# A change to a kernel

A Trainium2 kernel in raw Bass. Each change is traced through the code before it is run; then its result is given, and at the end why.

## The inputs

From the reference program:

~~~python
D_MODEL = 2048
BATCH = 1
SEQ = 1024
DEPTH = 2
DEC_BATCH = 8
DEC_SEQ = 1
PAST_LEN = 8192
PAGE_SIZE = 128
N_A_LAYERS = DEPTH // 2
N_B_LAYERS = DEPTH - N_A_LAYERS
LRU_WIDTH = D_MODEL
LRU_BLOCKS = 8
LRU_BLOCK_W = LRU_WIDTH // LRU_BLOCKS
CONV_W = 4
LRU_C = 8.0
HEAD_DIM = 64
N_Q_HEADS = D_MODEL // HEAD_DIM
N_KV_HEADS = 8
GROUP = N_Q_HEADS // N_KV_HEADS
ATT_WIDTH = N_Q_HEADS * HEAD_DIM
KV_WIDTH = N_KV_HEADS * HEAD_DIM
WINDOW = 128
BLOCK = WINDOW
N_BUCKETS = 32
MAX_DISTANCE = 128
RMS_EPS = 1e-6
NEG_INF = -1e30
kernel_name = "yoco_rglru_swa_sink_decoder_step"
_drawn_inputs = setup_inputs
def setup_inputs(seed: int = 0) -> dict:
    key = jax.random.key(seed)
    ks = jax.random.split(key, 32)
    def nrm(k, shape, scale):
        return jax.random.normal(k, shape, jnp.float32) * scale
    win_rows = min(WINDOW, PAST_LEN)
    u = jax.random.uniform(ks[10], (N_A_LAYERS, LRU_WIDTH), jnp.float32, 0.9, 0.999)
    s = u ** (1.0 / LRU_C)
    a_lambda = jnp.log(s) - jnp.log1p(-s)
    return {
        "x_prompt": nrm(ks[0], (BATCH, SEQ, D_MODEL), 1.0),
        "x_sample": nrm(ks[1], (DEC_BATCH, DEC_SEQ, D_MODEL), 1.0),
        "state_conv": nrm(ks[2], (N_A_LAYERS, DEC_BATCH, CONV_W - 1, LRU_WIDTH), 1.0),
        "state_h": nrm(ks[3], (N_A_LAYERS, DEC_BATCH, LRU_WIDTH), 0.5),
        "cache_k": nrm(ks[4], (DEC_BATCH, win_rows, N_KV_HEADS, HEAD_DIM), 1.0),
        "cache_v": nrm(ks[5], (DEC_BATCH, win_rows, N_KV_HEADS, HEAD_DIM), 1.0),
        "a_norm_pre": 1.0 + nrm(ks[6], (N_A_LAYERS, D_MODEL), 0.05),
        "a_norm_post": 1.0 + nrm(ks[7], (N_A_LAYERS, D_MODEL), 0.05),
        "a_w_in": nrm(ks[8], (N_A_LAYERS, D_MODEL, 2 * LRU_WIDTH), D_MODEL ** -0.5),
        "a_conv_w": nrm(ks[9], (N_A_LAYERS, CONV_W, LRU_WIDTH), CONV_W ** -0.5),
        "a_conv_b": nrm(ks[11], (N_A_LAYERS, LRU_WIDTH), 0.02),
        "a_w_r": nrm(ks[12], (N_A_LAYERS, LRU_BLOCKS, LRU_BLOCK_W, LRU_BLOCK_W), LRU_BLOCK_W ** -0.5),
        "a_b_r": nrm(ks[13], (N_A_LAYERS, LRU_WIDTH), 0.02),
        "a_w_i": nrm(ks[14], (N_A_LAYERS, LRU_BLOCKS, LRU_BLOCK_W, LRU_BLOCK_W), LRU_BLOCK_W ** -0.5),
        "a_b_i": nrm(ks[15], (N_A_LAYERS, LRU_WIDTH), 0.02),
        "a_lambda": a_lambda,
        "a_w_out": nrm(ks[16], (N_A_LAYERS, LRU_WIDTH, D_MODEL), LRU_WIDTH ** -0.5),
        "kv_norm": 1.0 + nrm(ks[17], (D_MODEL,), 0.05),
        "w_kv": nrm(ks[18], (D_MODEL, 2 * KV_WIDTH), D_MODEL ** -0.5),
        "b_norm_pre": 1.0 + nrm(ks[19], (N_B_LAYERS, D_MODEL), 0.05),
        "b_norm_post": 1.0 + nrm(ks[20], (N_B_LAYERS, D_MODEL), 0.05),
        "b_w_qg": nrm(ks[21], (N_B_LAYERS, D_MODEL, 2 * ATT_WIDTH), D_MODEL ** -0.5),
        "b_sinks": nrm(ks[22], (N_B_LAYERS, N_Q_HEADS), 1.0),
        "b_w_out": nrm(ks[23], (N_B_LAYERS, ATT_WIDTH, D_MODEL), ATT_WIDTH ** -0.5),
        "rel_bias_table": nrm(ks[24], (N_BUCKETS, N_Q_HEADS), 0.5),
    }
def setup_inputs(seed=0):
    import zlib
    import numpy as np
    out = dict(_drawn_inputs(seed))
    spreads = {}
    factors = {'a_b_r': 8.0, 'a_b_i': 7.35, 'b_sinks': 7.483}
    for name, (base, spread) in spreads.items():
        noise = np.random.default_rng([zlib.crc32(name.encode()), seed]).standard_normal(out[name].shape)
        drawn = base * np.exp(spread * noise) if base else spread * noise
        out[name] = __import__('jax').numpy.asarray(drawn.astype(out[name].dtype))
    for name, factor in factors.items():
        out[name] = (out[name] * factor).astype(out[name].dtype)
    return out
~~~

## The kernel

This version passes the check below. Parts that the changes do not touch are left out, as marked.

~~~python
from contextlib import ExitStack
import concourse.bass as bass
import concourse.mybir as mybir
import numpy as np
F32 = mybir.dt.float32
F32R = mybir.dt.float32r
ALU = mybir.AluOpType
ACT = mybir.ActivationFunctionType
AXX = mybir.AxisListType.X
P = 128
D = 2048
SEQ = 1024
NB = 8
NT = SEQ + NB
GROUPS = 3
TG = NT // GROUPS
KT = D // P
QK = 4
NQ = KT // QK
BLK = 128
NBLK = SEQ // BLK
# ... lines 22 to 28 left out
EPS = 1e-6
# ... lines 30 to 33 left out
R_GPRE, R_GPOST, R_CW, R_CB, R_BR, R_BI, R_LAM, R_GKV, R_BPRE, R_BPOST, R_SC, R_SH = 0, 1, 2, 6, 7, 8, 9, 10, 11, 12, 13, 37
NROW = R_SH + NB
NOC = 20
# ... lines 37 to 55 left out
def program(nc, t, ctx):
    def sb(name, shape, dt=F32, where=ctx):
        return where.enter_context(nc.sbuf_tensor(name, shape, dt))
# ... lines 59 to 69 left out
    land = xsp[:, :, :, :].bitcast(F32)
    wsp = sb("wsp", [P, NQ, 2, QK, P], F32R)
    raw = sb("raw", [P, NQ, QK, P])
    rstd = sb("rstd", [P, NT])
    prm = sb("prm", [P, KT, NROW])
# ... lines 75 to 78 left out
    ident = sb("ident", [P, P])
    ones = sb("ones", [P, P])
    warm = sb("warm", [P, 3])
# ... lines 82 to 107 left out
    acc = sb("acc", [P, NT], where=z)
    stg = sb("stg", [P, 4, 2, NT], where=z)
    rows = sb("rows", [NOC, D], where=z)
# ... lines 111 to 124 left out
    qz = sb("qz", [P, NB * 72], where=z)
# ... lines 126 to 128 left out
    fin = stg[:, 2:4].rearrange("p a b n -> p (a b n)")
# ... lines 130 to 133 left out
    ps = ctx.enter_context(nc.psum_tensor("ps", [P, 8, 512], F32))
    SETS = (0, 3)
    OC_BANKS = (2, 5, 6, 7)
    FIRST = [(c, kq) for pair in ((0, 1), (2,), (3,)) for c in ((1, 0, 2) if pair == (3,) else (0, 2, 1)) for kq in pair]
    FIRST_BANK = (0, 3, 6)
    FIRST_DONE = [max(n for n, (c, _) in enumerate(FIRST) if c == m) + 1 for m in range(3)]
    X0, X1 = 6, 7
    S = {n: sem(n) for n in (
        "held const_in par_in tab_in x_in0 x_in1 x_in2 x_turned par_turned x_staged x_squared x_hi x_lo xt_out0 xt_out1 "
        "dve_step act_step bias_mm bias_sb bias_out blk_out root_in root_done diag diag_mm rstd_ready tab_ready raw0 "
        "raw1 raw2 raw3 w_gained w_hi w_split w_used psum_read ri_done r_read i_read i_turned cv_ready conv_hi conv_lo "
        "gs_ready gt_ready w_ready root y_ready y_out0 y_out1 o_sq o_out0 o_out1 acc_ready norm_mm land_in0 land_in1 "
# ... lines 146 to 152 stand in the diff
    CREDIT = NQ
    Q_O1 = 16 * A_ITERS
    Q_O1B = Q_O1 + 64
    Q_B = Q_O1B + 64
    Q_O2 = Q_B + 160
    Q_O2B = Q_O2 + 64
    RAW_O1B = [n * A_ITERS + KT for n in (4, 4, 5, 5)]
    RAW_O2B = [n + KT + 10 * B_ITERS + KT for n in RAW_O1B]
    Q_END = Q_O2B + 64
    C_O1, C_B, C_O2 = Q_O1 // NQ, Q_B // NQ, Q_O2 // NQ
# ... lines 163 to 165 left out
    W_O2 = W_B + 160
    W_O2B = W_O2 + 64
    RA, RB = 640, NT - 640
    HALF = RA // 2
    HEAD, TAIL = ((0, HALF), (HALF, HALF)), ((RA, RB),)
    A_COLS = tuple((g * TG, TG) for g in range(GROUPS))
    B_COLS = HEAD + TAIL
# ... lines 173 to 178 stand in the diff
        eng.wait_ge(s, v)
        eng.sem_inc(S["held"], 1)
    def chunk_done(eng, c):
        eng.wait_ge(S["w_used"], c * NQ + NQ + CREDIT)
    class Chain:
        def __init__(self, eng, s, base=0, per=0, i=0):
            self.eng, self.s, self.base, self.per, self.i, self.n = eng, s, base, per, i, 0
        def step(self, op):
            op.then_inc(self.s, 1)
            self.n += 1
        def wait(self):
            self.eng.wait_ge(self.s, self.i * self.per + (self.base + self.n))
        def link(self, op):
            self.step(op)
            self.wait()
# ... lines 194 to 209 left out
    def _(sp):
        sp.dma_start(ident[:], t["ident"]).then_inc(S["const_in"], 16)
# ... lines 212 to 225 left out
        for n in range(9):
            slot = n % 3
# ... lines 228 to 234 left out
            if n < 8:
                sp.dma_start(xr[:, slot, :], t["x_prompt"][0, n * P:(n + 1) * P, :]).then_inc(S[f"x_in{slot}"], 16)
            else:
                sp.dma_start(xr[0:NB, slot, :], xs).then_inc(S[f"x_in{slot}"], 16)
        sp.dma_start(t["sample_conv"][0, :, 0:2, :], t["state_conv"][0, :, 1:3, :]).then_inc(S["state_out"], 16)
        def quarter(slot, src, split_before):
            sp.wait_ge(S["w_split"], split_before + 1 + CREDIT)
            sp.dma_start(raw[:, slot, :, :], src).then_inc(RAW[slot], 16)
# ... lines 243 to 245 left out
        def lands(kq, used, stored, srcs, n=QK):
# ... lines 247 to 249 left out
            for half, src, cols in srcs:
                sp.dma_start(land[:, kq * QK:kq * QK + n, half, 0:cols],
                             src[kq * QK:kq * QK + n, :, 0:cols].rearrange("k p n -> p k n")).then_inc(LAND[kq], 16)
        def a_loads(i, first):
# ... lines 254 to 259 left out
            for slot, w in ((0, w_r), (1, w_i)):
                sp.wait_ge(S["w_split"], b + 2 * NQ + slot + 1 + CREDIT)
                sp.dma_start(raw[:, slot, :, :].rearrange("p a b -> p (a b)").rearrange("p (k c) -> p k c", k=2),
                             w[bass.ds(i, 1)].rearrange("o p k c -> p (o k) c")).then_inc(RAW[slot], 16)
# ... lines 264 to 284 left out
        for kq in range(NQ):
# ... lines 286 to 288 left out
            for half, src in ((1, x_t), (0, o_t)):
                sp.dma_start(land[:, kq * QK:kq * QK + QK, half, RA:NT], src[kq * QK:kq * QK + QK, :, RA:NT].rearrange("k p n -> p k n"))\
                    .then_inc(LAND[kq], 16)
        def group(i, first):
            b = i * 40 + W_B
            for c, (what, j) in enumerate(B_CHUNKS):
                if what == "q":
                    sp.wait_ge(S["b_used"], i * 4 + j + 1)
                    sp.dma_start(bb[:, j % 2, :, :], bias_blk[bass.ds(i * 8 + j * 2, 2)].rearrange("h q k -> q h k"))\
                        .then_inc(S[f"b_in{j % 2}"], 16)
                if c == 5:
                    if not first:
                        sp.wait_ge(S["smp_dve"], i * 3 - 2)
                    for r0, n, j0 in ((1, P - 1, BLK), (0, 1, 2 * BLK - 1)):
                        sp.dma_start(sbias[:, r0:r0 + n], bias_row[bass.ds(i * NB, NB), j0:j0 + n]
                                     .rearrange("(o h) n -> o h n", o=1).to_broadcast([NB, NB, n]), allow_slow_non_contiguous=True).then_inc(S["smp_b_in"], 16)
# ... lines 305 to 323 left out
                chunk(w_ob, i * 256 + m * P, i * 8 + m * NQ + W_O2)
        with sp.Fori(0, O_ITERS) as i:
            for m in range(2):
                chunk(w_ob, i * 256 + m * P, i * 8 + m * NQ + W_O2B)
        for kq in range(NQ):
            sp.wait_ge(S["fin_turned"], kq * QK + QK)
            for m in range(2):
                sp.wait_ge(S[f"o_out{m}"], 16 + 16 * (3 * O_ITERS + kq * 2 + 2))
# ... lines 332 to 341 stand in the diff
    @block.gpsimd
    def _(pool):
        pool.sem_inc(S["w_split"], CREDIT)
        pool.memset(ones[:], 1.0).then_inc(S["ones_ready"], 1)
        def split(slot, loads, free, count, gain, k0, also=None, gained=None):
            hold(pool, RAW[slot], loads * 16)
            hold(pool, S["w_used"], free + 1 + CREDIT)
            if also is not None:
                hold(pool, S["ri_done"], also + 1)
            hi, lo, w = wsp[:, slot, 0], wsp[:, slot, 1], raw[:, slot]
            if gain is None:
                pool.tensor_copy(hi, w).then_inc(S["w_hi"], 1)
                hold(pool, S["w_hi"], count)
                pool.tensor_tensor(lo, w, hi.bitcast(F32), ALU.subtract).then_inc(S["w_split"], 1)
                return
            for k in range(QK):
                op = pool.tensor_scalar(w[:, k], w[:, k], prm[:, k0 + k, gain:gain + 1], 1.0, ALU.mult, ALU.mult)
            op.then_inc(S["w_gained"], 1)
            hold(pool, S["w_gained"], gained)
            for k in range(QK):
                op = pool.tensor_scalar(hi[:, k], w[:, k], 1.0, 1.0, ALU.mult, ALU.mult)
            op.then_inc(S["w_hi"], 1)
            hold(pool, S["w_hi"], count)
            pool.tensor_tensor(lo, w, hi.bitcast(F32), ALU.subtract).then_inc(S["w_split"], 1)
# ... lines 366 to 376 left out
        def out_phase(loads, qb, own):
            with pool.Fori(0, O_ITERS) as i:
                for m in range(2):
                    for j in range(NQ):
                        split(j, i * 2 + m + 1 + loads[j], i * 8 + m * NQ + j - NQ + qb, i * 8 + m * NQ + j + 1 + own, None, 0)
        def low_parts(done):
            with pool.Fori(0, O_ITERS) as i:
                for m in range(2):
                    for j in range(NQ):
                        hold(pool, S["w_hi2"], i * 8 + m * NQ + j + 1 + done)
# ... lines 387 to 391 left out
        loads = [n + 2 * KT for n in loads]
        def group(i, chunks):
            for c in chunks:
                for j in range(NQ):
                    split(j, i * NBC + c + 1 + loads[j], i * 40 + c * NQ + j - NQ + Q_B, i * 40 + c * NQ + j + 1 + W_O1B,
                          R_GKV if c < 2 else R_BPRE, j * QK, gained=i * 40 + c * NQ + j + 1)
        with pool.Fori(0, B_ITERS) as i:
            group(i, range(NBC))
# ... lines 400 to 405 stand in the diff
        pe.sem_inc(S["ri_done"], 1)
        pe.wait_ge(S["const_in"], 16)
        pe.wait_ge(S["par_in"], 16 * 12)
        for k in range(KT):
            op = pe.transpose(ps[:, X0 + k // 8, (k % 8) * NROW:(k % 8 + 1) * NROW], xr[0:NROW, 2, k * P:(k + 1) * P],
                              ident[0:NROW, 0:NROW])
        op.then_inc(S["x_turned"], 1)
        pe.wait_ge(S["par_turned"], 2)
        def turn_x(n):
            w = P if n < 8 else NB
            pe.wait_ge(S[f"x_in{n % 3}"], 16 * (n // 3 + 1))
            for j in range(NQ):
                if n >= 1:
                    pe.wait_ge(S["x_staged"], (n - 1) * NQ + j + 1)
                for k in range(QK):
                    op = pe.transpose(ps[:, 4 + j, k * P:k * P + w],
                                      xr[0:w, n % 3, (j * QK + k) * P:(j * QK + k + 1) * P], ident[0:w, 0:w])
# ... lines 423 to 437 left out
        def token_rms():
            pe.wait_ge(S["ones_ready"], 1)
            for n in range(9):
# ... lines 441 to 443 left out
                pe.matmul(out, ones[0:w, :], dg[0:w, n % 2, 0:w], start=True, stop=True).then_inc(S["diag_mm"], 1)
        def gemm(c, w0, which, ready, parts=None, slots=range(NQ), order=range(NQ),
                 scored=None, cols=A_COLS):
            b0 = SETS[which]
# ... lines 448 to 451 left out
            pe.wait_ge(S["psum_read"], c + 1)
# ... lines 453 to 511 left out
        def first_chunks(c_base, w_base, ready, third_free):
            for n, (c, kq) in enumerate(FIRST):
                if kq == 0 and c < 2:
                    pe.wait_ge(S["psum_read"], c_base + c + 1)
# ... lines 516 to 527 left out
        def out_chunk(c, w0, which, cols):
            b0 = SETS[which]
            pe.wait_ge(S["psum_read"], c + 1)
# ... lines 531 to 539 left out
        def range_sum(count, cols, bank):
            pe.wait_ge(S["acc_ready"], count)
            for g, (at, w) in enumerate(cols):
                op = pe.matmul(ps[:, bank + g, 0:w], ones[:], acc[:, at:at + w], start=True, stop=True)
            op.then_inc(S["norm_mm"], 1)
# ... lines 545 to 550 left out
        pe.wait_ge(S["psum_read"], C_O1 + 5)
# ... lines 552 to 564 left out
        def opening():
# ... lines 566 to 573 left out
            pe.wait_ge(S["psum_read"], C_B + 1)
            pe.wait_ge(S["x1_lo"], KT)
# ... lines 576 to 580 left out
            for j in range(NQ):
# ... lines 582 to 585 left out
                pe.wait_ge(S["x1_lo"], KT + j * QK + QK)
                products(j, (2,)).then_inc(S["w_used"], 1)
        def scores(i, j, b, bank):
            n = i * 32 + j * NBLK + b
            pe.wait_ge(S["s_read"], n + 1)
            if b == 0:
                pe.wait_ge(S["psum_read"], i * NBC + Q_CHUNK[j] + C_B + 3)
# ... lines 593 to 621 left out
        def turn_kv(i):
            pe.wait_ge(S["psum_read"], i * NBC + C_B + 4)
# ... lines 624 to 631 left out
        def sample_turn(i):
            pe.wait_ge(S["o_read"], i * 32 + 33)
            pe.wait_ge(S["pt_lo"], i * 32 + 33)
            pe.wait_ge(S["smp_k_in"], i * 32 + 32)
            for b in range(NB):
                op = pe.transpose(ps[:, X0 + b // 4, (b % 4) * P:(b % 4 + 1) * P], kcv[:, b, :], ident[:])
            op.then_inc(S["smp_pe"], 1)
        def sample_scores(i):
            pe.wait_ge(S["smp_q"], i * 4 + 4)
            pe.wait_ge(S["smp_act"], i * 4 + 2)
            for b in range(NB):
                op = pe.matmul(ps[0:HD, X0, 0:P], qz[:, b * HD:(b + 1) * HD], kst[:, b, :], start=(b == 0), stop=(b == NB - 1))
            op.then_inc(S["smp_pe"], 1)
        def sample_probs(i):
            hold(pe, S["smp_dve"], i * 3 + 2)
            pe.transpose(ps[:, X0, P:P + HD], sp_, ident[0:HD, 0:HD]).then_inc(S["smp_pe"], 1)
        def sample_mix(i):
            pe.wait_ge(S["smp_act"], i * 4 + 4)
            pe.wait_ge(S["smp_v_in"], i * 32 + 32)
            for b in range(NB):
                op = pe.matmul(ps[:, X1, b * NB:(b + 1) * NB], kcv[:, b, :], spT[:, b * NB:(b + 1) * NB], start=True, stop=True)
            op.then_inc(S["smp_pe"], 1)
        def body(i, first):
# ... lines 655 to 664 left out
            for j, c in enumerate(ATT_AT):
                for b in range(NBLK):
                    at(c * 8 + b + 2, lambda j=j, b=b: turn(i, j, b))
            for j, c in enumerate(ATT_AT):
                bank = SETS[(c + 1) % 2]
                for b in range(NBLK):
                    at(c * 8 + b, lambda j=j, b=b, bank=bank: scores(i, j, b, bank))
            for c in range(NBC):
# ... lines 673 to 676 left out
                if c - 1 in ATT_AT:
                    scored = i * 32 + ATT_AT.index(c - 1) * NBLK + NBLK + 1
                if c == 3:
                    pe.wait_ge(S["kv_ready"], i + 1)
                gemm(i * NBC + c + C_B, i * 40 + c * NQ + W_B, c % 2, None, parts[c], scored=scored, cols=B_COLS)
            sample_mix(i)
        body(0, True)
        with pe.Fori(1, B_ITERS) as i:
            body(i, False)
        def final_turn(k, n):
# ... lines 687 to 698 stand in the diff
        first_chunks(C_O2, W_O2, KT, samples_read)
        out_chunk(3 + C_O2, 3 * NQ + W_O2, 1, HEAD)
        with pe.Fori(2, O_ITERS) as i:
            for m in range(2):
                out_chunk(i * 2 + m + C_O2, i * 8 + m * NQ + W_O2, m, HEAD)
        for m in range(KT):
            out_chunk(m + KT + C_O2, m * NQ + W_O2B, m % 2, TAIL)
            if m == 0:
                range_sum(4, HEAD, X0)
# ... lines 708 to 716 stand in the diff
            act.sem_inc(S[f"x1_out{s}"], 16)
        for n in ("o_out0", "o_out1", "y_out0", "y_out1", "yb_out0", "yb_out1", "fin_out0", "fin_out1"):
            act.sem_inc(S[n], 16)
        act.sem_inc(S["kv_out"], 64)
        act.sem_inc(S["pt_ready"], 1)
        act.sem_inc(S["pt_lo"], 1)
        act.sem_inc(S["r_read"], 1)
        act.sem_inc(S["fin_sb"], 2)
        act.wait_ge(S["x_turned"], 1)
        for n in range(2):
            act.activation(prm[:, n * 8:n * 8 + 8, :].rearrange("p a b -> p (a b)"), ps[:, X0 + n, 0:8 * NROW], ACT.Copy)\
                .then_inc(S["par_turned"], 1)
        act.wait_ge(S["root_in"], 1)
        act.activation(spt[:, 1, :], spt[:, 0, :], ACT.Exp, scale=-1.0).then_inc(S["root_done"], 1)
        for n in range(9):
            w = P if n < 8 else NB
# ... lines 733 to 746 left out
        act.dma_start(bias_row[:, :], rstd[0:NH, 0:BW]).then_inc(S["bias_out"], 16)
# ... lines 748 to 751 left out
        act.activation(sxs[:, 1, 0:8], sxs[:, 0, 0:8], ACT.Sqrt).then_inc(S["root_done"], 1)
        act.activation(sxs[0:NB, 1, 8:9], sxs[0:NB, 0, 8:9], ACT.Sqrt).then_inc(S["root_done"], 1)
        def conv_hi(i, g):
            act.activation(csp[:, g % 2, 0, :, :], cv[:, :, grp(g)], ACT.Copy).then_inc(S["conv_hi"], 1)
# ... lines 756 to 760 left out
        def restage(loaded, cols, quarters, tiles=QK):
            for kq in quarters:
                act.wait_ge(LAND[kq], loaded)
                for k in range(kq * QK, kq * QK + tiles):
                    act.activation(xsp[:, k, 0, 0:cols], land[:, k, 1, 0:cols], ACT.Copy).then_inc(S["stage_hi"], 1)
        A_STEPS = 12
        def recurrent(i, last):
# ... lines 768 to 772 left out
            for g in range(GROUPS):
                for m in range(2):
# ... lines 775 to 778 left out
                    act.activation(hm, ps[:, X0, 0:TG], ACT.Tanh, bias=hbr[:, bass.ds(k, 1)], scale=0.5).then_inc(S["r_read"], 1)
# ... lines 780 to 793 left out
            act.activation(h[:, :, :], h[:, :, :], ACT.Sqrt).then_inc(S["root"], 1)
# ... lines 795 to 797 left out
            if last:
# ... lines 799 to 801 left out
                for m in range(2):
                    act.wait_ge(S["y_ready"], i * 2 + m + 1)
                    act.activation(xsp[:, KT - 2 + m, 0, :], (gs[:], g1)[m], ACT.Copy).then_inc(S["stage_hi"], 1)
# ... lines 805 to 811 left out
        def split_hi(loads, q0, m, j):
            act.wait_ge(RAW[j], 16 * (loads[j] + m + 1))
            act.wait_ge(S["w_used"], m * NQ + j - NQ + q0 + 1 + CREDIT)
            act.activation(wsp[:, j, 0], raw[:, j], ACT.Copy).then_inc(S["w_hi2"], 1)
        def out_read(c_base, done, c, cols, first=None):
            slot = c % 2
# ... lines 818 to 823 left out
            act.wait_ge(S[f"o_out{slot}"], (c + done) // 2 * 16 + 16)
            act.wait_ge(S["o_sq"], c + done + 1)
# ... lines 826 to 828 left out
            op.then_inc(S["psum_read"], 1)
            act.wait_ge(S["psum_read"], c + c_base + 3)
            at, w = cols[0][0], sum(w for _, w in cols)
            act.dma_start(o_t[row, :, at:at + w], stg[:, slot, 0, at:at + w]).then_inc(S[f"o_out{slot}"], 16)
        def first_pass(c_base, done, lo):
            with act.Fori(lo, O_ITERS - 1) as i:
                for m in range(2):
# ... lines 836 to 838 left out
                    act.wait_ge(S["o_sq"], c + done + 1)
# ... lines 840 to 842 left out
                    op.then_inc(S["psum_read"], 1)
                    act.wait_ge(S["psum_read"], c + c_base + 3)
                    act.dma_start(o_t[bass.ds(c, 1), :, 0:RA].rearrange("o p n -> (o p) n"), stg[:, m, 0, 0:RA]).then_inc(S[f"o_out{m}"], 16)
        def head_loads(kq, done, x):
            for m in range(2):
                act.wait_ge(S[f"o_out{m}"], 16 + 16 * (done // 2 + kq * 2 + 2))
            for half, src in ((0, o_t), (1, x)):
                act.dma_start(land[:, kq * QK:kq * QK + QK, half, 0:RA], src[kq * QK:kq * QK + QK, :, 0:RA].rearrange("k p n -> p k n"))\
                    .then_inc(LAND[kq], 16)
        def roots(done, places):
            for n, r in enumerate(places):
                act.wait_ge(S["root_in"], done + n + 1)
                act.activation(r, r, ACT.Sqrt).then_inc(S["root_done"], 1)
        def x1_tile(k, n):
# ... lines 857 to 859 left out
            act.activation(xsp[:, k, 0, at:at + w], x1, ACT.Copy).then_inc(S["x1_hi"], 1)
            if n < KT:
                if k >= 2:
                    act.wait_ge(S["x1_acc"], k - 1)
                act.activation(fin[:, (4 + k % 2) * RA:(5 + k % 2) * RA], x1, ACT.Square).then_inc(S["x1_sq"], 1)
            else:
                if k >= 4:
                    act.wait_ge(S["x1_sum"], k - 3)
                act.activation(stg[:, k // 2 % 2, k % 2, 0:w], x1, ACT.Square).then_inc(S["x1_sq"], 1)
# ... lines 869 to 877 left out
        act.dma_start(t["prompt_conv"][0, 0], rows[0:3, :]).then_inc(S["state_out"], 16)
        act.dma_start(t["sample_conv"][0, :, 2, :], rows[3:11, :]).then_inc(S["state_out"], 16)
        act.dma_start(t["prompt_h"][0], rows[11:12, :]).then_inc(S["state_out"], 16)
        act.dma_start(t["sample_h"][0], rows[12:20, :]).then_inc(S["state_out"], 16)
# ... lines 882 to 911 left out
        def keys_values(i):
            act.wait_ge(S["psum_read"], i * NBC + C_B + 3)
# ... lines 914 to 919 left out
            act.activation(kvo[:, 0, :], ps[:, X1, 3 * P:4 * P], ACT.Copy).then_inc(S["v_hi"], 1)
            act.activation(ol[HD:HD + NB, 0:P], ps[0:NB, 3, 0:P], ACT.Copy)
            act.activation(kvo[:, 1, :], ps[:, 3, P:2 * P], ACT.Copy)
            act.activation(ol[HD:HD + NB, P:2 * P], ps[0:NB, 3, 2 * P:3 * P], ACT.Copy).then_inc(S["kv_ready"], 1)
# ... lines 924 to 927 left out
            act.dma_start(sk[:, col], ol[HD:HD + NB, P:2 * P]).then_inc(S["kv_out"], 16)
            act.dma_start(sv[:, col], ol[HD:HD + NB, 0:P]).then_inc(S["kv_out"], 16)
# ... lines 930 to 938 left out
        def turned(i, j, b):
# ... lines 940 to 944 left out
            else:
                act.activation(pt[:, :, :].rearrange("p h c -> p (h c)"), ps[:, X0, :], ACT.Copy).then_inc(S["pt_ready"], 1)
        def output_low(i, j, b):
            act.wait_ge(S["o_done"], i * 32 + j * NBLK + b + 1)
            act.activation(ol[0:HD, :], ps[HD:P, X1, 0:2 * BLK], ACT.Copy).then_inc(S["o_low"], 1)
# ... lines 950 to 957 left out
        def sample_keys(i):
            act.wait_ge(S["s_read"], i * 32 + 33)
            act.dma_start(kcv, ck[:, :, bass.ds(i * P, P)]).then_inc(S["smp_k_in"], 16)
        def sample_new_key(i):
            act.wait_ge(S["smp_k_in"], i * 32 + 16)
            act.wait_ge(S["kv_out"], i * 64 + 128)
            act.dma_start(kcv[0:1, :, :], skn[:, :, bass.ds(i * P, P)]).then_inc(S["smp_k_in"], 16)
        def sample_turned(i):
            act.wait_ge(S["smp_pe"], i * 4 + 1)
            act.dma_start(kcv, cv_[:, :, bass.ds(i * P, P)]).then_inc(S["smp_v_in"], 16)
            for n in range(2):
                act.activation(kst[:, n * 4:n * 4 + 4, :].rearrange("p a b -> p (a b)"), ps[:, X0 + n, :], ACT.Copy)\
                    .then_inc(S["smp_act"], 1)
        def sample_new_value(i):
            act.wait_ge(S["smp_v_in"], i * 32 + 16)
            act.dma_start(kcv[0:1, :, :], svn[:, :, bass.ds(i * P, P)]).then_inc(S["smp_v_in"], 16)
        def sample_exp(i):
            act.wait_ge(S["smp_dve"], i * 3 + 1)
            act.activation(sx[:, 3:4], sx[:, 2:3], ACT.Exp)
            act.activation(sp_, sp_, ACT.Exp, bias=sx[:, 1:2], accum_out=sx[:, 4:5]).then_inc(S["smp_act"], 1)
        def sample_probs(i):
            act.wait_ge(S["smp_pe"], i * 4 + 3)
            act.activation(spT, ps[:, X0, P:P + HD], ACT.Copy).then_inc(S["smp_act"], 1)
        def attention(i, last):
# ... lines 982 to 994 left out
            if last:
                for kq, at in enumerate((79.5, 81, 83)):
# ... lines 997 to 1001 left out
        def last_tiles(i):
            act.wait_ge(S["w_used"], Q_O2 + CREDIT)
            for j in (2, 3):
                act.wait_ge(S["y_ready"], i * 4 + j + 1 + 2 * A_ITERS)
                act.activation(xsp[:, i * 4 + j, 0, 0:SEQ], q[:, j % 2, 0:SEQ], ACT.Copy).then_inc(S["stage_hi"], 1)
        with act.Fori(0, B_ITERS - 1) as i:
            attention(i, False)
        attention(B_ITERS - 1, True)
# ... lines 1010 to 1028 stand in the diff
        first_pass(C_O2, 2 * KT, 2)
        out_read(C_O2, 2 * KT, KT - 2, HEAD)
        act.activation(warm[:, 2:3], ident[:, 0:1], ACT.Sqrt)
        for j in range(NQ):
            split_hi(RAW_O2B, Q_O2B, 0, j)
        out_read(C_O2, 2 * KT, KT - 1, HEAD)
        for n in range(4):
            act.wait_ge(S[f"x1_out{n}"], 144)
        head_loads(0, 2 * KT, x1_t)
        for m in range(KT):
            if m < KT - 1:
                for j in range(NQ):
                    split_hi(RAW_O2B, Q_O2B, m + 1, j)
            out_read(C_O2, 2 * KT, m + KT, TAIL)
            if m == 0:
                roots(8, [rstd[:, at:at + w] for at, w in HEAD])
            if m in LOAD_AT:
                head_loads(LOAD_AT[m], 2 * KT, x1_t)
# ... lines 1047 to 1056 stand in the diff
        for n, v in (("psum_read", 2), ("o_sq", 2), ("s_read", 1),
                     ("o_read", 1), ("i_read", 1)):
            dve.sem_inc(S[n], v)
        dve.wait_ge(S["tab_in"], 112)
        own.step(dve.memset(tab[NBUCKET:NBUCKET + 1, :], 1.0))
        own.link(dve.tensor_scalar(nsks[:], nsks[:], -1.0, None, ALU.mult))
        dve.tensor_scalar(nsk[:], nsk[:], -1.0, None, ALU.mult).then_inc(S["tab_ready"], 1)
        dve.wait_ge(S["par_turned"], 2)
        lam = prm[:, :, R_LAM]
        own.link(dve.tensor_scalar(spt[:, 2, :], lam, -1.0, None, ALU.mult))
        dve.tensor_tensor(spt[:, 0, :], lam, spt[:, 2, :], ALU.max).then_inc(S["root_in"], 1)
        own.step(dve.tensor_scalar(hbr[:], prm[:, :, R_BR], 0.5, None, ALU.mult))
        own.step(dve.tensor_scalar(hbi[:], prm[:, :, R_BI], 0.5, None, ALU.mult))
        own.link(dve.tensor_scalar(spt[:, 2, :], spt[:, 2, :], 0.0, 2.0, ALU.max, ALU.mult))
        dve.wait_ge(S["root_done"], 1)
        e_, s_, s2_ = spt[:, 1, :], spt[:, 0, :], spt[:, 3, :]
        own.link(dve.tensor_scalar(s_, e_, 2.0, None, ALU.add))
        own.link(dve.reciprocal(s_, s_))
        own.link(dve.tensor_tensor(s_, s_, e_, ALU.mult))
        own.link(dve.tensor_tensor(s2_, s_, s_, ALU.mult))
        own.link(dve.tensor_scalar(sp2[:], s2_, 1.0 / 17.0, 1.0 / 15.0, ALU.mult, ALU.add))
# ... lines 1078 to 1080 left out
        own.link(dve.scalar_tensor_tensor(out=sp2[:], in0=sp2[:], scalar=4.0, in1=s_, op0=ALU.mult, op1=ALU.mult))
# ... lines 1082 to 1096 left out
        dve.tensor_copy(rstd[0:NH, 0:BW], ps[0:NH, 3, 0:BW]).then_inc(S["bias_sb"], 1)
        def mean_eps(out, in_):
            return dve.tensor_scalar(out, in_, 1.0 / D, EPS, ALU.mult, ALU.add)
        own.step(mean_eps(sxs[:, 0, 0:8], sxs[:, 0, 0:8]))
        mean_eps(sxs[0:NB, 0, 8:9], sxs[0:NB, 0, 8:9]).then_inc(S["root_in"], 1)
        dve.wait_ge(S["root_done"], 3)
        own.step(dve.reciprocal(sxs[:, 1, 0:8], sxs[:, 1, 0:8]))
        own.link(dve.reciprocal(sxs[0:NB, 1, 8:9], sxs[0:NB, 1, 8:9]))
        for n in range(9):
            w = P if n < 8 else NB
            if n >= 2:
                dve.wait_ge(S["diag_mm"], n - 1)
            dve.tensor_scalar(dg[0:w, n % 2, 0:w], ident[0:w, 0:w], sxs[0:w, 1, n:n + 1], None, ALU.mult).then_inc(S["diag"], 1)
        dve.wait_ge(S["diag_mm"], 9)
        dve.wait_ge(S["bias_out"], 16)
        own.step(dve.tensor_copy(rstd[:, 0:512], ps[:, 6, :]))
        own.step(dve.tensor_copy(rstd[:, 512:SEQ], ps[:, 7, :]))
        dve.tensor_copy(rstd[:, SEQ:NT], ps[:, 0, 3 * P:3 * P + NB]).then_inc(S["rstd_ready"], 1)
# ... lines 1115 to 1120 stand in the diff
            for g, (at, w) in enumerate(cols):
                src = ps[:, SETS[which] + g, 0:w]
                if scale is None:
                    op = dve.tensor_tensor(dst[:, at:at + w], src, rstd[:, at:at + w], ALU.mult)
                else:
                    op = dve.scalar_tensor_tensor(out=dst[:, at:at + w], in0=src, scalar=scale, in1=rstd[:, at:at + w],
                                                  op0=ALU.mult, op1=ALU.mult)
                if last is None:
# ... lines 1129 to 1131 left out
        def silu(n, dst, which, cols=A_COLS):
            for g, (at, w) in enumerate(cols):
                dve.wait_ge(S["gt_ready"], n * GROUPS + g + 1)
                op = dve.scalar_tensor_tensor(out=dst[:, at:at + w], in0=ps[:, SETS[which] + g, 0:w], scalar=1.0,
                                              in1=dst[:, at:at + w], op0=ALU.add, op1=ALU.mult)
            op.then_inc(S["psum_read"], 1)
        A_STEPS = 22
        base = own.end()
        def restage(before, cols, quarters, tiles=QK):
            for n, kq in enumerate(quarters):
# ... lines 1142 to 1145 left out
        def recurrent(i, last):
            own = Chain(dve, S["dve_step"], base, A_STEPS, i)
            for m in range(2):
# ... lines 1149 to 1154 left out
                dve.wait_ge(S["psum_read"], c + 3)
# ... lines 1156 to 1178 left out
            for g in range(GROUPS):
                for m in range(2):
# ... lines 1181 to 1183 left out
                    dve.scalar_tensor_tensor(out=cv[:, m, grp(g)], in0=ps[:, X1, 0:TG], scalar=1.0, in1=cv[:, m, grp(g)],
                                             op0=ALU.add, op1=ALU.mult).then_inc(S["i_read"], 1)
# ... lines 1186 to 1199 left out
            for m in range(2):
# ... lines 1201 to 1208 left out
                dve.wait_ge(S["psum_read"], i * 4 + 6)
# ... lines 1210 to 1224 left out
        def add_squares(c_base, done, c, slot, cols):
            at, w = cols[0][0], sum(w for _, w in cols)
            dve.wait_ge(S["psum_read"], c + c_base + 3)
            dve.wait_ge(S["o_sq"], c + done + 2)
            dve.tensor_tensor(acc[:, at:at + w], acc[:, at:at + w], stg[:, slot, 1, at:at + w], ALU.add).then_inc(S["o_sq"], 1)
        def first_pass(c_base, done):
# ... lines 1231 to 1233 left out
            dve.wait_ge(S["o_sq"], done + KT + 2)
            dve.sem_inc(S["acc_ready"], 1)
        def inverse_root(summed, done, places):
            dve.wait_ge(*summed)
            for out, sums in places:
                mean_eps(out, sums).then_inc(S["root_in"], 1)
            for n, (out, _) in enumerate(places):
                dve.wait_ge(S["root_done"], 1 + done + n + 1)
                op = dve.reciprocal(out, out)
            return op
        own = Chain(dve, S["dve_step"], base)
# ... lines 1245 to 1251 left out
        def x1_tile(k, n):
# ... lines 1253 to 1255 left out
            dve.wait_ge(LAND[k // QK], 48 if n < KT else 80)
# ... lines 1257 to 1259 left out
            if n < KT:
                own.link(dve.tensor_tensor(ps[:, 1:3, 0:HALF], halves(o), ps[:, X0:X0 + 2, 0:HALF], ALU.mult))
                dve.scalar_tensor_tensor(out=halves(x1), in0=ps[:, 1:3, 0:HALF], scalar=prm[:, k, R_GPOST:R_GPOST + 1], in1=halves(x),
                                         op0=ALU.mult, op1=ALU.add).then_inc(S["x1_ready"], 1)
            else:
                own.link(dve.tensor_tensor(ps[:, 4, 0:w], o, ps[:, 3, 0:w], ALU.mult))
                dve.scalar_tensor_tensor(out=x1, in0=ps[:, 4, 0:w], scalar=prm[:, k, R_GPOST:R_GPOST + 1], in1=x,
                                         op0=ALU.mult, op1=ALU.add).then_inc(S["x1_ready"], 1)
        def x1_low(k, n):
            at, w = (0, RA) if n < KT else (RA, RB)
            x1 = fin[:, (k % 4) * RA:(k % 4) * RA + w]
            dve.wait_ge(S["x1_hi"], n + 1)
            dve.tensor_tensor(xsp[:, k, 1, at:at + w], x1, xsp[:, k, 0, at:at + w].bitcast(F32), ALU.subtract).then_inc(S["x1_lo"], 1)
# ... lines 1273 to 1278 left out
            else:
                dve.wait_ge(S["x1_acc"], k)
                op = dve.tensor_tensor(total if k < KT - 1 else halves(acc[:, 0:RA]), sq, total, ALU.add)
            op.then_inc(S["x1_acc"], 1)
        for m in range(KT):
# ... lines 1284 to 1288 left out
            if m == KT - 2:
                inverse_root((S["norm_mm"], 2), 4, [(rstd[:, at:at + w], ps[:, X0 + g, 0:w]) for g, (at, w) in enumerate(HEAD)])\
                    .then_inc(S["rstd_ready"], 1)
# ... lines 1292 to 1296 left out
            if m == X1_AT[KT - 1] - 1:
                x1_low(KT - 1, KT - 1)
                dve.wait_ge(S["x1_acc"], KT)
                dve.sem_inc(S["acc_ready"], 1)
        dve.wait_ge(S["o_sq"], 2 * KT + 2)
        dve.sem_inc(S["acc_ready"], 1)
# ... lines 1303 to 1308 left out
        inverse_root((S["x1_sum"], KT), 7, [(rstd[:, RA:NT], ps[:, X1, 0:RB])]).then_inc(S["rstd_ready"], 1)
        dve.wait_ge(S["rstd_ready"], 3)
        for s in range(4):
            dve.wait_ge(S[f"x1_out{s}"], 144)
        dve.sem_inc(S["b_used"], 2)
        def softmax_in(i, j, b, own):
# ... lines 1315 to 1328 left out
            if b == NBLK - 1:
                dve.sem_inc(S["b_used"], 1)
# ... lines 1331 to 1347 left out
        def probs_lo(i, j, b):
            dve.wait_ge(S["pt_ready"], i * 32 + j * NBLK + b + 2)
            lo = BLK if b == 0 else 0
            dve.tensor_tensor(ptl[:, :, lo:2 * BLK], ps[:, X0, :].rearrange("p (h c) -> p h c", h=2)[:, :, lo:2 * BLK],
                              pt[:, :, lo:2 * BLK].bitcast(F32), ALU.subtract).then_inc(S["pt_lo"], 1)
# ... lines 1353 to 1359 left out
        def chunk_out(i, c):
# ... lines 1361 to 1366 left out
            elif what == "q":
                dve.wait_ge(S[f"yb_out{j % 2}"], i * 32 + 16 * (j // 2) + 16)
                evac(cc, q[:, j % 2, :], c % 2, scale=0.125, last=S["psum_read"], cols=B_COLS)
                dve.wait_ge(S["psum_read"], cc + 3)
# ... lines 1371 to 1374 left out
                op.then_inc(S["smp_q"], 1)
            else:
                evac(cc, gb, c % 2, cols=B_COLS)
        def gate_out(i, c, step, own):
# ... lines 1379 to 1381 left out
            else:
                dve.wait_ge(S["psum_read"], i * NBC + c + C_B + 3)
                own.step(dve.tensor_copy(gsm[:, bass.ds(i * 4 + j, 1), :].rearrange("p o n -> p (o n)"), gb[:, SEQ:NT]))
                dve.wait_ge(S["o_read"], i * 32 + j * NBLK + NBLK + 1)
# ... lines 1386 to 1388 left out
        def sample_max(i, own):
# ... lines 1390 to 1395 left out
            dve.tensor_tensor(sx[:, 2:3], sx[:, 1:2], sk, ALU.subtract).then_inc(S["smp_dve"], 1)
        def sample_scale(i, own):
            dve.wait_ge(S["smp_act"], i * 4 + 3)
            own.link(dve.tensor_tensor(sx[:, 5:6], sx[:, 3:4], sx[:, 4:5], ALU.add))
            own.link(dve.reciprocal(sx[:, 5:6], sx[:, 5:6]))
            dve.tensor_scalar(sp_, sp_, sx[:, 5:6], None, ALU.mult).then_inc(S["smp_dve"], 1)
        def sample_out(i):
            dve.wait_ge(S["smp_pe"], i * 4 + 4)
# ... lines 1404 to 1407 left out
            op.then_inc(S["smp_dve"], 1)
# ... lines 1409 to 1433 left out
        def sample_gate(tiles, own):
            own.wait()
            dve.wait_ge(S["smp_dve"], 3 * (tiles.stop // 4))
            own.link(dve.scalar_tensor_tensor(out=qs[:, tiles, 0, :], in0=qs[:, tiles, 0, :], scalar=0.5, in1=gsm[:, tiles, :],
                                              op0=ALU.mult, op1=ALU.mult))
        def y_stage(kq, own):
# ... lines 1440 to 1442 left out
            own.step(dve.tensor_tensor(xsp[:, k4, 1, SEQ:NT], qs[:, k4, 0, :], xsp[:, k4, 0, SEQ:NT].bitcast(F32), ALU.subtract))
            for n in range(QK):
                k = kq * QK + n
                y = land[:, k, 1, 0:SEQ] if k < KT - 2 else q[:, k % 2, 0:SEQ]
# ... lines 1447 to 1453 left out
        own = Chain(dve, S["dve_step"], base + B_STEPS * (B_ITERS - 1))
        attention(B_ITERS - 1, own, True)
        clear_acc()
        def final(k, n, at, w, landed):
            slot = fin[:, (k % 6) * RA:(k % 6) * RA + w]
            dve.wait_ge(LAND[k // QK], landed)
            if n >= 6:
                dve.wait_ge(S["fin_turned"], n - 5)
            own.link(dve.tensor_tensor(slot, land[:, k, 0, 0:w], rstd[:, at:at + w], ALU.mult))
            dve.scalar_tensor_tensor(out=slot, in0=slot, scalar=prm[:, k, R_BPOST:R_BPOST + 1], in1=land[:, k, 1, 0:w],
# ... lines 1464 to 1470 stand in the diff
                dve.wait_ge(S["rstd_ready"], 4)
# ... lines 1472 to 1483 stand in the diff
def kernel(**inputs):
    import concourse.bacc as bacc
    from concourse.bass_utils import run_bass_kernel_spmd
    nc = bacc.Bacc("TRN2", target_bir_lowering=False, num_devices=1)
    arrays, t = {}, {}
    for name, a in {**inputs, "ident": np.eye(P, dtype=np.float32), "onehot": bucket_one_hot()}.items():
        a = np.ascontiguousarray(a)
# ... lines 1491 to 1496 left out
    return tuple(r.results[0][f"out_{name}"] for name, _ in _OUTS)
~~~

## The check

Each version is built for the chip and then run in the instruction-level simulator with its race detector on. The run must end, and the outputs must be finite and agree with the reference within bounds. A version can fail by a data race, a semaphore race, a deadlock, NaN or inf, wrong values, a read of memory that it has not written, or a refusal by the build. The simulator fills memory that was never written with NaN and refuses most reads of bytes that still belong to an earlier tile.

## Change 1, to the kernel above

~~~diff
--- before.py
+++ after.py
@@ -146,7 +146,7 @@
         "land_in2 land_in3 stage_hi stage_used x1_ready x1_scaled x1_back x1_sum x1_sq x1_out0 x1_out1 x1_out2 x1_out3 "
         "oc_ready oc_turned oc_sb state_out s_done s_read negm p_exp p_ready p_turned pt_ready o_done o_read b_in0 "
         "b_in1 v_turned v_hi v_lo kv_ready pt_lo o_low kv_out yb_out0 yb_out1 fin_ready fin_turned fin_sb fin_out0 "
-        "fin_out1 ys_out smp_k_in smp_v_in smp_b_in smp_q smp_pe smp_act smp_dve ones_ready b_used w_hi2 x1_hi x1_lo x1_acc").split()}
+        "fin_out1 ys_out fin_out2 fin_out3 fin_og fin_pt fin_pool fin_smp rstd_sb smp_k_in smp_v_in smp_b_in smp_q smp_pe smp_act smp_dve ones_ready b_used w_hi2 x1_hi x1_lo x1_acc").split()}
     LAND = [S[f"land_in{i}"] for i in range(NQ)]
     RAW = [S[f"raw{i}"] for i in range(NQ)]
     G1_SLOTS = (2, 3, 2, 3)
@@ -173,6 +173,14 @@
     X1_AT = [3 + n * 11 // KT for n in range(KT)]
     FIN_AT = [3 + n * 12 // KT for n in range(KT)]
     LOAD_AT = {-1: 0, 1: 1, 3: 2, 5: 3}
+    POOL_TILES = tuple(range(2, KT, 3))
+    DVE_TILES = tuple(k for k in range(KT) if k not in POOL_TILES)
+    END_BANK = (1, 4, 0, 3)
+    def end_slot(k):
+        n = len(POOL_TILES) + DVE_TILES.index(k) % 5 if k in DVE_TILES else POOL_TILES.index(k)
+        return fin[:, n * RB:(n + 1) * RB]
+    def end_out(k):
+        return stg[:, k % 2, k // 2 % 2, 0:(NBLK - RA // BLK) * BLK]
     def grp(g):
         return slice(g * TG, (g + 1) * TG)
     def hold(eng, s, v):
@@ -332,10 +340,16 @@
             for half, src in ((1, x1_t), (0, o_t)):
                 sp.dma_start(land[:, kq * QK:kq * QK + QK, half, 0:RB], src[kq * QK:kq * QK + QK, :, RA:NT].rearrange("k p n -> p k n"))\
                     .then_inc(LAND[kq], 16)
+        yp = t["y_prompt"][0].rearrange("(b p) (k c) -> k p b c", p=P, c=P)
+        for k in range(KT):
+            sp.wait_ge(S["fin_sb"], 2 + KT + k + 1)
+            sp.dma_start(yp[k, :, RA // BLK:NBLK, :], end_out(k).rearrange("p (b c) -> p b c", c=P)).then_inc(S[f"fin_out{k % 4}"], 16)
+        sp.wait_ge(S["fin_smp"], KT // 4)
+        sp.dma_start(t["y_sample"].rearrange("b o n -> (b o) n"), rows[0:NB, :]).then_inc(S["ys_out"], 16)
         sp.wait_ge(S["state_out"], 16 * 5)
         sp.wait_ge(S["kv_out"], 64 * B_ITERS + 64)
-        sp.wait_ge(S["fin_out0"], 16 * 17)
-        sp.wait_ge(S["fin_out1"], 16 * 17)
+        for n in range(4):
+            sp.wait_ge(S[f"fin_out{n}"], 16 * 13 if n < 2 else 16 * 4)
         sp.wait_ge(S["ys_out"], 16)
         for s in range(4):
             sp.wait_ge(S[f"x1_out{s}"], 144)
@@ -400,6 +414,21 @@
         loads = [n + NBC * B_ITERS for n in loads]
         out_phase(loads, Q_O2, W_O2 - 64)
         low_parts(64)
+        def gained(k):
+            pool.wait_ge(LAND[k // QK], 160)
+            pool.tensor_scalar(end_slot(k), land[:, k, 0, 0:RB], prm[:, k, R_BPOST:R_BPOST + 1], 1.0, ALU.mult, ALU.mult)\
+                .then_inc(S["fin_og"], 1)
+        pool.wait_ge(S["fin_turned"], KT)
+        for k in POOL_TILES[:-1]:
+            gained(k)
+        pool.wait_ge(S["rstd_sb"], 1)
+        for n, k in enumerate(POOL_TILES):
+            if n == len(POOL_TILES) - 2:
+                gained(POOL_TILES[-1])
+            pool.wait_ge(S["fin_og"], len(POOL_TILES) - (n < len(POOL_TILES) - 2))
+            pool.tensor_tensor(end_slot(k), end_slot(k), rstd[:, RA:NT], ALU.mult).then_inc(S["fin_pt"], 1)
+            pool.wait_ge(S["fin_pt"], n + 1)
+            pool.tensor_tensor(end_slot(k), end_slot(k), land[:, k, 1, 0:RB], ALU.add).then_inc(S["fin_pool"], 1)
     @block.tensor
     def _(pe):
         pe.sem_inc(S["w_used"], CREDIT)
@@ -687,12 +716,22 @@
             b0, slot = SETS[n % 2] + 1, fin[:, (k % 6) * RA:(k % 6 + 1) * RA]
             pe.wait_ge(S["fin_ready"], n + 1)
             pe.wait_ge(S["fin_sb"], n + 1)
-            blocks = RA // BLK if n < KT else NBLK - RA // BLK
-            for b in range(blocks):
+            for b in range(RA // BLK):
                 op = pe.transpose(ps[:, b0 + b // 4, (b % 4) * P:(b % 4 + 1) * P], slot[:, b * BLK:(b + 1) * BLK], ident[:])
-            if n >= KT:
-                op = pe.transpose(ps[0:NB, b0 + 1, 0:P], slot[:, RB - NB:RB], ident[:])
             op.then_inc(S["fin_turned"], 1)
+        def end_turn(k):
+            if k in DVE_TILES:
+                pe.wait_ge(S["fin_ready"], KT + DVE_TILES.index(k) + 1)
+            else:
+                pe.wait_ge(S["fin_pool"], POOL_TILES.index(k) + 1)
+            pe.wait_ge(S["fin_sb"], KT + max(k - 1, 2))
+            if k >= 8 and k % 4 == 0:
+                pe.wait_ge(S["fin_smp"], k // 4 - 1)
+            slot = end_slot(k)
+            for b in range(NBLK - RA // BLK):
+                pe.transpose(ps[:, END_BANK[k % 4], b * P:(b + 1) * P], slot[:, b * BLK:(b + 1) * BLK], ident[:])
+            pe.transpose(ps[0:NB, (2, 5)[k // 4 % 2], k % 4 * P:(k % 4 + 1) * P], slot[:, RB - NB:RB], ident[:])\
+                .then_inc(S["fin_turned"], 1)
         def samples_read():
             pe.wait_ge(S["smp_act"], 4 * B_ITERS)
             pe.wait_ge(S["smp_dve"], 3 * B_ITERS)
@@ -708,9 +747,12 @@
             for k in range(KT):
                 if FIN_AT[k] == m:
                     final_turn(k, k)
-        range_sum(5, TAIL, X0)
+        pe.wait_ge(S["acc_ready"], 5)
+        pe.matmul(ps[:, X0, 0:RB], ones[:], acc[:, RA:NT], start=True, stop=False)
+        pe.wait_ge(S["psum_read"], 2 * KT + C_O2 + 2)
+        pe.matmul(ps[:, X0, 0:RB], ones[:], stg[:, 1, 1, RA:NT], start=False, stop=True).then_inc(S["norm_mm"], 1)
         for k in range(KT):
-            final_turn(k, k + KT)
+            end_turn(k)
     @block.scalar
     def _(act):
         for s in range(4):
@@ -1010,19 +1052,22 @@
         yp = t["y_prompt"][0].rearrange("(b p) (k c) -> k p b c", p=P, c=P)
         def final_out(k, n):
             b0, s = SETS[n % 2] + 1, n % 2
-            b_lo, b_hi = (0, RA // BLK) if n < KT else (RA // BLK, NBLK)
-            w = (b_hi - b_lo) * BLK
-            yn = stg[:, s, 0, 0:w]
+            yn = stg[:, s, 0, 0:RA]
             act.wait_ge(S["fin_turned"], n + 1)
             act.wait_ge(S[f"fin_out{s}"], 16 * (n // 2) + 16)
-            act.activation(yn[:, 0:min(w, 512)], ps[:, b0, 0:min(w, 512)], ACT.Copy)
-            if n < KT:
-                op = act.activation(yn[:, 512:w], ps[:, b0 + 1, 0:w - 512], ACT.Copy)
-            else:
-                op = act.activation(rows[0:NB, k * P:(k + 1) * P], ps[0:NB, b0 + 1, 0:P], ACT.Copy)
-            op.then_inc(S["fin_sb"], 1)
+            act.activation(yn[:, 0:512], ps[:, b0, 0:512], ACT.Copy)
+            act.activation(yn[:, 512:RA], ps[:, b0 + 1, 0:RA - 512], ACT.Copy).then_inc(S["fin_sb"], 1)
             act.wait_ge(S["fin_sb"], n + 3)
-            act.dma_start(yp[k, :, b_lo:b_hi, :], yn.rearrange("p (b c) -> p b c", c=P)).then_inc(S[f"fin_out{s}"], 16)
+            act.dma_start(yp[k, :, 0:RA // BLK, :], yn.rearrange("p (b c) -> p b c", c=P)).then_inc(S[f"fin_out{s}"], 16)
+        def end_read(k):
+            act.wait_ge(S["fin_turned"], KT + k + 1)
+            if k % 4 < 2:
+                act.wait_ge(S[f"fin_out{k % 4}"], 16 * (9 + k // 4))
+            elif k >= 4:
+                act.wait_ge(S[f"fin_out{k % 4}"], 16 * (k // 4))
+            act.activation(end_out(k), ps[:, END_BANK[k % 4], 0:(NBLK - RA // BLK) * BLK], ACT.Copy).then_inc(S["fin_sb"], 1)
+            if k % 4 == 3:
+                act.activation(rows[0:NB, (k - 3) * P:(k + 1) * P], ps[0:NB, (2, 5)[k // 4 % 2], :], ACT.Copy).then_inc(S["fin_smp"], 1)
         for n, c in enumerate((1, 0, 2)):
             out_read(C_O2, 2 * KT, n, HEAD, first=c)
         out_read(C_O2, 2 * KT, 3, HEAD)
@@ -1047,10 +1092,12 @@
             for k in range(KT):
                 if FIN_AT[k] == m:
                     final_out(k, k)
-        roots(10, [rstd[:, RA:NT]])
+        act.wait_ge(S["norm_mm"], 5)
+        act.activation(ps[:, X0, 0:RB], ps[:, X0, 0:RB], ACT.Sqrt, bias=warm[:, 1:2], scale=1.0 / D).then_inc(S["root_done"], 1)
+        act.wait_ge(S["rstd_ready"], 5)
+        act.activation(rstd[:, RA:NT], ps[:, X0, 0:RB], ACT.Copy).then_inc(S["rstd_sb"], 1)
         for k in range(KT):
-            final_out(k, k + KT)
-        act.dma_start(t["y_sample"].rearrange("b o n -> (b o) n"), rows[0:NB, :]).then_inc(S["ys_out"], 16)
+            end_read(k)
     @block.vector
     def _(dve):
         own = Chain(dve, S["dve_step"])
@@ -1115,6 +1162,7 @@
         dve.wait_ge(S["rstd_ready"], 1)
         dve.wait_ge(S["xt_out0"], 16 * 5)
         dve.wait_ge(S["xt_out1"], 16 * 4)
+        own.step(dve.memset(warm[:, 1:2], EPS))
         own.link(dve.memset(u[:, 0:4], 0.0))
         def evac(c, dst, which, scale=None, last=None, cols=A_COLS):
             chunk_done(dve, c)
@@ -1464,7 +1512,8 @@
                                      op0=ALU.mult, op1=ALU.add).then_inc(S["fin_ready"], 1)
         first_pass(C_O2, 2 * KT)
         for m in range(KT):
-            add_squares(C_O2, 2 * KT, m + KT, m % 2, TAIL)
+            if m < KT - 1:
+                add_squares(C_O2, 2 * KT, m + KT, m % 2, TAIL)
             if m == 0:
                 inverse_root((S["norm_mm"], 4), 8, [(rstd[:, at:at + w], ps[:, X0 + g, 0:w]) for g, (at, w) in enumerate(HEAD)])\
                     .then_inc(S["rstd_ready"], 1)
@@ -1472,12 +1521,21 @@
             for k in range(KT):
                 if FIN_AT[k] == m + 1:
                     final(k, k, 0, RA, 128)
-        dve.wait_ge(S["o_sq"], 4 * KT + 2)
-        dve.sem_inc(S["acc_ready"], 1)
-        inverse_root((S["norm_mm"], 5), 10, [(rstd[:, RA:NT], ps[:, X0, 0:RB])]).then_inc(S["rstd_ready"], 1)
+            if m == KT - 2:
+                dve.wait_ge(S["o_sq"], 4 * KT + 1)
+                dve.sem_inc(S["acc_ready"], 1)
+        dve.wait_ge(S["root_done"], 12)
+        dve.reciprocal(ps[:, X0, 0:RB], ps[:, X0, 0:RB]).then_inc(S["rstd_ready"], 1)
         dve.wait_ge(S["rstd_ready"], 5)
-        for k in range(KT):
-            final(k, k + KT, RA, RB, 160)
+        for d, k in enumerate(DVE_TILES):
+            slot, w = end_slot(k), ps[:, X1, 0:RB]
+            dve.wait_ge(LAND[k // QK], 160)
+            dve.wait_ge(S["fin_ready"], KT + d)
+            if d >= 5:
+                dve.wait_ge(S["fin_turned"], KT + DVE_TILES[d - 5] + 1)
+            own.link(dve.scalar_tensor_tensor(out=w, in0=land[:, k, 0, 0:RB], scalar=prm[:, k, R_BPOST:R_BPOST + 1], in1=ps[:, X0, 0:RB],
+                                              op0=ALU.mult, op1=ALU.mult))
+            dve.tensor_tensor(slot, land[:, k, 1, 0:RB], w, ALU.add).then_inc(S["fin_ready"], 1)
 _OUTS = [("y_prompt", (1, SEQ, D)), ("y_sample", (NB, 1, D)), ("prompt_conv", (1, 1, 3, D)), ("prompt_h", (1, 1, D)),
          ("prompt_k", (1, BLK, NKV, HD)), ("prompt_v", (1, BLK, NKV, HD)), ("sample_conv", (1, NB, 3, D)),
          ("sample_h", (1, NB, D)), ("sample_k", (NB, 1, NKV, HD)), ("sample_v", (NB, 1, NKV, HD))]
~~~

### Trace

1. Hunks in order.
- Semaphores: adds `fin_out2 fin_out3 fin_og fin_pt fin_pool fin_smp rstd_sb`.
- Helpers: `POOL_TILES` = 2,5,8,11,14; eleven `DVE_TILES` = 0,1,3,4,6,7,9,10,12,13,15; `END_BANK` = 1,4,0,3; `end_slot` in `fin` (RB = 392); `end_out` in `stg[:, 0:2]`, 384 columns.
- SP: 16 tail stores, the `y_sample` store, new final counts.
- Pool: tail tiles through `fin_og`, `rstd_sb`, `fin_pt`, `fin_pool`.
- PE: `final_turn` head only; `end_turn` writes `END_BANK` and banks 2/5; two-matmul sum into bank 6.
- ACT: `end_read`; Sqrt in bank 6; copy of bank 6 to `rstd[:, RA:NT]`.
- DVE: `memset(warm[:, 1:2], EPS)`; last `add_squares` dropped; reciprocal in bank 6; tail tiles through bank 7.

2. Counts. `fin_out0/1` start at 16, receive 8 head stores each (144 = 16·9), then 4 tail stores: 208 = 16·13. `fin_out2/3` start at 0 and reach 64. Both match SP's last waits. `fin_sb` starts at 2, is 18 after the head, and `end_read(k)` makes it 19+k, SP's value. `root_done`: the old wait was 1+10+0+1 = 12, and the new Sqrt supplies the same increment. `o_sq`: the last add is m = 14, c = 30, waiting for 64 and giving 65 = 4·16+1. `rstd_ready` 5 now comes from the reciprocal. All reachable.

3. The sum. Does the second matmul read the right squares? `add_squares` for c = 31 would have read `stg[:, 1, 1, 640:1032]` after `psum_read >= c + c_base + 3` = C_O2+34. The new wait `2 * KT + C_O2 + 2` is C_O2+34 and the operand is the same slice. Is bank 6 free for `start=True`? DVE's m = 0 `inverse_root` reads banks 6 and 7 and waits `rstd_ready` 4 before it increments `acc_ready` at m = 14; PE waits `acc_ready` 5. No matmul lies between the two, so the accumulation holds. 392 columns fit a bank.

4. `warm[:, 1:2]`. It is written by `own.step`, and the next `own.link` waits for both steps. ACT reads it after `norm_mm` 5, behind `acc_ready` 5 from DVE. The extra step moves the chain total, and `base = own.end()` follows it; the body of `end` is left out. The other printed writer of `warm` writes column 2 (`warm[:, 2:3]`); further writers may be left out.

5. Legality. Pool operands are `fin`, `land`, `prm`, `rstd`, all SBUF. Each DVE instruction has one PSUM tensor input: `in1=ps[:, X0, ...]` in the first, `w` in the second. All PSUM writes are fp32. ACT's Sqrt runs in place in PSUM with an SBUF bias. No new space is allocated: ten slots use 3920 of 4128 `fin` columns.

6. `fin` slots. Pool owns slots 0–4 and waits `fin_turned >= 16`, all head transposes. `gained` runs for 2,5,8,11 (`fin_og` 4); n = 0..2 wait 5−1 = 4; at n = 3 `gained(14)` gives 5, and n = 3,4 wait 5. DVE uses slots 5–9, columns 1960–3919, overlapping head slots. Is the first write ordered after the head transposes? Those precede the `norm_mm` 5 matmul on PE, the chain runs `norm_mm` 5 → `root_done` 12 → `rstd_ready` 5, and the Trainium skill, "TensorE: Matmul & The Clock Gate", states that matmuls start and end in program order. Reuse: d = 5 (k = 7) takes slot 5 after `fin_turned >= 16+0+1`; d = 10 (k = 15) takes slot 5 after 16+7+1 = 24, tile 7's turn. Bank 7 reuse waits `fin_ready >= 16+d`, the previous add. Closed.

7. End banks. `end_turn(k)` waits `fin_sb >= 16 + max(k−1, 2)`: 18 for k = 0..3, all head copies; k = 4 waits 19, `end_read(0)` of bank 1; k = 15 waits 30, `end_read(11)` of bank 3. Banks 0 and 3 from `out_chunk` are covered by `psum_read` C_O2+34. Banks 2/5: k = 0..3 write bank 2, ACT reads it after `fin_turned` 20, PE meanwhile writes bank 5; k = 8 waits `fin_smp` 1, k = 12 waits 2. PE and ACT never share a bank here.

8. `end_out`. k = 0,1 use `stg[:, k, 0]` and wait `fin_out` 144; k = 4 waits 160; k = 6 waits `fin_out2` 16. k = 2,3 write `stg[:, 0, 1, 0:384]` and `stg[:, 1, 1, 0:384]` without a wait; the tail squares sit in columns 640–1031, and the head squares were consumed before `acc_ready` 4. One DMA per semaphore is in flight, since the next copy waits for it. Do the last `o_out` stores matter? They read columns 640–1031, disjoint from 0–383.

9. `rstd[:, RA:NT]`. ACT writes it after `rstd_ready` 5 and Pool reads after `rstd_sb` 1. DVE's head `final` reads columns 0–639 only. Ordered.

10. Bank 6 after the reciprocal. ACT: `act.wait_ge(S["rstd_ready"], 5)` then `act.activation(rstd[:, RA:NT], ps[:, X0, 0:RB], ACT.Copy).then_inc(S["rstd_sb"], 1)`. DVE: `dve.wait_ge(S["rstd_ready"], 5)`, then for d = 0 `LAND[0] >= 160`, `fin_ready >= 16`, and `scalar_tensor_tensor(..., in1=ps[:, X0, 0:RB])`. Does anything order these two reads? `fin_ready` is already 16 from the head. `LAND[0]` 160 comes from SP loads gated by `fin_turned` 4 and `o_out` values set before ACT's copy in its stream. Only Pool waits on `rstd_sb`. For d = 0..4 DVE has no wait that depends on ACT's copy. From d = 5 the waits are on `fin_turned` 17 and up; order through Pool arrives only with tile 2's turn. So one increment releases ScalarE and VectorE onto bank 6, all 128 partitions, columns 0–391. The Trainium skill, "PSUM — Partial Sum Buffer", states that any two engines on one bank and quadrant at once raise a collision, a ScalarE read against a VectorE read included, and that colliding readers mostly get wrong data. This is an unordered bank conflict.

11. Hang check. Pool needs `rstd_sb`, which ACT gives before any `end_read`. `end_turn(2)` needs `fin_pool` 1, which depends on nothing later. DVE d = 5 needs turn 0; ACT k = 4 needs SP's store 0, gated by `fin_sb` 19. SP issues the `LAND` loads before these stores, gated by `o_out` increments from ACT's `out_read`. No cycle appears.

12. Weighing. Counts, operands, slot reuse and the arithmetic (Sqrt of sum/D + EPS, reciprocal, gain, residual) close. The one open fault is step 10: no ordering edge exists on any schedule between ACT's copy of bank 6 and DVE's first five reads of it. Both accesses are reads, and whether the race detector flags a read pair on one bank the Trainium skill does not say; the hardware rule makes it a conflict. The forecast is a data race in the form of a PSUM bank conflict on bank 6, with a pass as the second possibility.

Verdict before the run: it fails with a data race (chance of passing: 27 in 100).

### Result

The version failed with a data race.

~~~text
PsumBankConflict: PSUM bank conflict (core 0): DVE READ(ps) and the earlier Activation READ(ps) both use PSUM bank 6, partitions 0-31, and nothing orders them: the earlier instruction is Activation instruction #1729 and engine DVE is only synchronized with Activation instructions through #1728.
Prior Instruction I-14516 : ACT Activation wait:S[rstd_ready]>=5 out=[dt.float32@rstd_set+640:[[1032, 128], [1, 392]]] in=[dt.float32@ps_set+3072:[[4096, 128], [1, 392]], 0, 1, 0] func=ActivationFunctionType.Copy  update:S[rstd_sb]++1
Current Instruction I-18005 : DVE TensorScalarPtr wait:S[fin_ready]>=16 out=[dt.float32@ps_set+3584:[[4096, 128], [1, 392]]] in=[dt.float32@xsp_set:[[33024, 128], [1, 392]], dt.float32@prm_set+12:[[720, 128], [1, 1]], dt.float32@ps_set+3072:[[4096, 128], [1, 392]]] op0=AluOpType.mult reverse0=False op1=AluOpType.mult reverse1=False apply_transpose=False is_tensor_scalar_addr=False is_scalar_tensor_tensor=True is_tensor_tensor_scan=False negate_second_output=False  update:S[dve_step]++1
~~~

## Trying a fix

Step 10 found it: #1729 is the Copy that signals `rstd_sb`, and DVE, synchronized through #1728 (the Sqrt, via `root_done`), reads bank 6 at `fin_ready` >= 16. DVE needs that signal before its first tile; one wait there covers all eleven reads.

~~~diff
--- before.py
+++ after.py
@@ -1528,4 +1528,5 @@
         dve.reciprocal(ps[:, X0, 0:RB], ps[:, X0, 0:RB]).then_inc(S["rstd_ready"], 1)
         dve.wait_ge(S["rstd_ready"], 5)
+        dve.wait_ge(S["rstd_sb"], 1)
         for d, k in enumerate(DVE_TILES):
             slot, w = end_slot(k), ps[:, X1, 0:RB]
~~~

The Copy's own completion now precedes every DVE tail read of bank 6, and the Copy waits only for DVE's earlier reciprocal, so no cycle forms. `rstd_sb` gets one increment and both Pool and DVE wait for at least 1, so no count changes. The remaining risk is a fault the first one hid, above all a left-out write to `warm[:, 1:2]` that would spoil the bias. A pass is likely. Chance of passing: 80 in 100.

The patched version passed the check.

The pass confirms that the one wait clears the message and that no second fault shows in the simulated run; the patched version was not run on a chip. It cures the fault: DVE reads bank 6 only after ACT's copy has completed. The forecast guessed at a left-out write to `warm[:, 1:2]`; the passing check gives no sign of one.

## Why change 1 failed

The rule is the one that step 10 cites: two engines on one bank and quadrant at once collide, a ScalarE read against a VectorE read included. Before the change, DVE wrote the tail's reciprocal into `rstd[:, RA:NT]` in SBUF and its tail tiles read it there, so ACT had no reason to read bank 6 after the reciprocal.

A run on a chip would be harmed whenever the reads overlap: the skill page reports status 1004 and mostly wrong data for colliding readers (not run on a chip).

The trace in hindsight. Step 10 decided it. In the failing version seven DVE reads of bank 6, d = 0..6, are unordered against ACT's copy. d = 5 and d = 6 wait on `fin_turned` 17 and 18, the turns of tiles 0 and 1, which need no Pool work. Order first arrives at d = 7 (`fin_turned` 20, after tile 2's turn and `fin_pool` 1). The result settles step 12's doubt: the detector flags a read against a read on one bank. Step 4 rested on the left-out `end` and other `warm` writers, step 3 on the left-out writer of the squares; the patched version keeps the printed lines of both steps and passes.

To carry over. When a change keeps a shared value such as a reciprocal root in PSUM, check that any two of TensorE, ScalarE and VectorE that access the same bank and 32-partition quadrant are ordered by a wait, directly or through other engines, even when both only read.
